# A change to a kernel

A Trainium2 kernel in Tile. Each change is traced through the code before it is run; then its result is given, and at the end why.

## The inputs

From the reference program:

~~~python
D_MODEL = 1024
BATCH = 1
SEQ = 1024
DEPTH = 1
D_MIX = D_MODEL
SC_WIDTH = D_MIX // 4
SC_GROUPS = 4
SC_KERNEL = 3
GDN_WIDTH = D_MIX // 2
GDN_HEADS = 4
GDN_HEAD_DIM = GDN_WIDTH // GDN_HEADS
GDN_CONV = 4
GDN_CHUNK = 64
SB_WIDTH = D_MIX - SC_WIDTH - GDN_WIDTH
SB_HEADS = 4
SB_HEAD_DIM = SB_WIDTH // SB_HEADS
SB_BLOCK = 128
D_FF = 256 * ((8 * D_MODEL // 3 + 255) // 256)
FFN_CONV = 3
NORM_EPS = 1e-6
SPLIT_SIZES = (SC_WIDTH, SC_WIDTH, SC_WIDTH,
               GDN_WIDTH, GDN_WIDTH, GDN_WIDTH, GDN_WIDTH, GDN_HEADS, GDN_HEADS,
               SB_WIDTH, SB_WIDTH, SB_WIDTH)
D_IN_PROJ = 3 * SC_WIDTH + 4 * GDN_WIDTH + 2 * GDN_HEADS + 3 * SB_WIDTH
kernel_name = 'hymba_style_conv_gdn_stickbreaking_hybrid'
_drawn_inputs = setup_inputs
def setup_inputs(seed: int = 0) -> dict:
    key = jax.random.key(seed)
    ks = jax.random.split(key, 16)
    f32 = jnp.float32
    nrm = lambda k, shape: jax.random.normal(k, shape, f32)
    dt = jnp.exp(jax.random.uniform(ks[6], (DEPTH, GDN_HEADS), f32, np.log(1e-3), np.log(1e-1)))
    return {
        'x': nrm(ks[0], (BATCH, SEQ, D_MODEL)),
        'w_norm_mix': 1.0 + 0.02 * nrm(ks[1], (DEPTH, D_MODEL)),
        'w_mix_in': nrm(ks[2], (DEPTH, D_MODEL, D_IN_PROJ)) * D_MODEL ** -0.5,
        'w_sconv': nrm(ks[3], (DEPTH, SC_KERNEL, SC_WIDTH)) * SC_KERNEL ** -0.5,
        'w_gdn_conv': nrm(ks[4], (DEPTH, GDN_CONV, 3 * GDN_WIDTH)) * GDN_CONV ** -0.5,
        'gdn_a_log': jnp.log(jax.random.uniform(ks[5], (DEPTH, GDN_HEADS), f32, 1.0, 16.0)),
        'gdn_dt_bias': dt + jnp.log(-jnp.expm1(-dt)),
        'w_gdn_norm': 1.0 + 0.02 * nrm(ks[7], (DEPTH, GDN_HEAD_DIM)),
        'w_mix_out': nrm(ks[8], (DEPTH, D_MIX, D_MODEL)) * D_MIX ** -0.5,
        'w_norm_ffn': 1.0 + 0.02 * nrm(ks[9], (DEPTH, D_MODEL)),
        'w_ffn_up': nrm(ks[10], (DEPTH, D_MODEL, 2 * D_FF)) * D_MODEL ** -0.5,
        'w_ffn_conv': nrm(ks[11], (DEPTH, FFN_CONV, 2 * D_FF)) * FFN_CONV ** -0.5,
        'w_ffn_down': nrm(ks[12], (DEPTH, D_FF, D_MODEL)) * D_FF ** -0.5,
        'w_norm_final': 1.0 + 0.02 * nrm(ks[13], (D_MODEL,)),
    }
def setup_inputs(seed=0):
    import zlib
    import numpy as np
    out = dict(_drawn_inputs(seed))
    spreads = {}
    factors = {'w_gdn_norm': 7.349, 'w_norm_ffn': 4.347, 'w_norm_final': 2.742}
    for name, (base, spread) in spreads.items():
        noise = np.random.default_rng([zlib.crc32(name.encode()), seed]).standard_normal(out[name].shape)
        drawn = base * np.exp(spread * noise) if base else spread * noise
        out[name] = __import__('jax').numpy.asarray(drawn.astype(out[name].dtype))
    for name, factor in factors.items():
        out[name] = (out[name] * factor).astype(out[name].dtype)
    return out
~~~

## The kernel

This version passes the check below.

~~~python
from contextlib import ExitStack
import concourse.bass as bass
import concourse.tile as tile
from concourse import mybir
from concourse._compat import with_exitstack
from concourse.masks import make_identity
F32 = mybir.dt.float32
F32R = mybir.dt.float32r
AF = mybir.ActivationFunctionType
ALU = mybir.AluOpType
PSUM = bass.MemoryType.PSUM
DRAM = bass.MemoryType.DRAM
P = 128
L = 1024
D = 1024
KT = D // P
NB = L // P
GH = 4
SH = 4
FF = 2816
NF = FF // P
EPS = 1e-6
NEG = -1e30
_OFF = dict(scb=0, scc=256, sch=512, gq=768, gk=1280, gv=1792, gz=2304, gab=2816, sq=2824, sk=3080, sv=3336)
CM = [("sq", 0), ("sk", 0), ("gk", 0), ("gk", 1), ("gk", 2), ("gk", 3), ("gq", 0), ("sq", 1), ("sk", 1),
      ("gq", 1), ("gq", 2), ("gq", 3), ("gv", 0), ("gz", 0), ("gv", 1), ("gv", 2),
      ("gz", 1), ("gv", 3), ("gz", 2), ("gz", 3),
      ("scc", 0), ("sch", 0), ("scc", 1), ("sch", 1), ("scb", 0), ("scb", 1)]
C_WN = 0
C_WG = C_WN + KT
C_SC = C_WG + 1
C_GC = C_SC + 2 * 3
C_FC = C_GC + 12 * 4
C_AL = C_FC + 44 * 3
C_DT = C_AL + 4
C_N = C_DT + 4
X_AT = (1, 3, 4, 5)
R_SB0 = (1.323, 7)
R_GATE = (0.111, 8)
R_SB1 = (1.008, 70)
R_DEC = (0.471, 71)
R_P1 = (0.291, 80)
R_INV = (0.532, 110)
R_REST = (1.728, 155)
R_MO = 1.98
LB = 3
LAG = 3
AHEAD = 8
HP = 10
@with_exitstack
def trunk(ctx: ExitStack, tc: tile.TileContext, xT, x, cst, wcm, wsv, wout, wnf, wup, wdn, wfin, out):
    nc = tc.nc
    sb = ctx.enter_context(tc.tile_pool(name="sb", bufs=1))
    dr = ctx.enter_context(tc.tile_pool(name="dr", bufs=1, space=DRAM))
    BUFS = dict(x8=8, e8=8, at=2, cv=4, s2=9, wr=2, wh=2, wl=2)
    def T(shape, dt, tag, name, bufs=None):
        return sb.tile(shape, dt, tag=tag, name=name, bufs=bufs or BUFS.get(tag, 1))
    def x8(shape, name, dt=F32):
        return T(shape, dt, "x8", name)
    def e8(shape, name, dt=F32):
        return T(shape, dt, "e8", name)
    def cv(name, dt=F32, tag="cv"):
        return T([P, 1024], dt, tag, name)
    def s2(name, dt=F32, shape=(P, 520)):
        return T(list(shape), dt, "s2", name)
    def small(shape, name, bufs=1):
        return T(shape, F32, name, name, bufs=bufs)
    def f32(ap):
        return ap.bitcast(F32)
    def copy(out_, in_, scale=None):
        if scale is None:
            nc.scalar.activation(out_, in_, AF.Copy)
        else:
            nc.scalar.activation(out_, in_, AF.Copy, scale=scale)
    def tt(eng, out_, a, b, op):
        eng.tensor_tensor(out_, a, b, op=op)
    def stt(out_, a, s, b, op0, op1):
        nc.vector.scalar_tensor_tensor(out_, a, s, b, op0=op0, op1=op1)
    mul, add, sub = ALU.mult, ALU.add, ALU.subtract
    ck = small([P, C_N], "ck")
    nc.scalar.dma_start(ck, cst)
    ident = small([P, P], "ident")
    make_identity(nc, ident)
    ones = small([P, P], "ones")
    nc.gpsimd.memset(ones, 1.0)
    negtri = small([P, P], "negtri")
    nc.gpsimd.memset(negtri, -1.0)
    nc.gpsimd.affine_select(negtri, negtri, pattern=[[1, P]], compare_op=ALU.is_ge, fill=0.0, base=0, channel_multiplier=-1)
    maskadd = small([P, P], "maskadd")
    nc.gpsimd.memset(maskadd, 0.0)
    nc.gpsimd.affine_select(maskadd, maskadd, pattern=[[1, P]], compare_op=ALU.is_ge, fill=NEG, base=0, channel_multiplier=-1)
    eps = small([P, 1], "eps")
    nc.gpsimd.memset(eps, EPS)
    kscr = dr.tile([GH, P, L], F32, name="kscr")
    qscr = dr.tile([GH, P, L], F32, name="qscr")
    vscr = dr.tile([GH, P, L], F32, name="vscr")
    zscr = dr.tile([GH, P, L], F32, name="zscr")
    gscr = dr.tile([NB * GH, P], F32, name="gscr")
    yscr = dr.tile([KT, P, L], F32, name="yscr")
    x2scr = dr.tile([NB, P, D], F32, name="x2scr")
    gmid = dr.tile([NF, P, L], F32, name="gmid")
    pp = ctx.enter_context(tc.tile_pool(name="psa", bufs=1, space=PSUM))
    ctx.enter_context(tc.manual_schedule(engines={mybir.EngineType.PE}))
    def mm(name):
        return pp.tile([P, 1024], F32, tag="mm", name=name, bufs=2)
    def ms(name):
        return pp.tile([P, 512], F32, tag="ms", name=name, bufs=4)
    def split_w(raw, shape, name, tags):
        h = T(shape, F32R, tags[0], name + "h")
        l = T(shape, F32R, tags[1], name + "l")
        copy(h, raw)
        tt(nc.gpsimd, l, raw, f32(h), sub)
        return h, l
    def load_w(src, shape, name, tags=("wh", "wl")):
        raw = T(shape, F32, "wr", name)
        nc.sync.dma_start(raw, src)
        return split_w(raw, shape, name, tags)
    xh, xl = [], []
    for i in range(KT // 2):
        xh.append(x8([P, 2, L], f"xh{i}", F32R))
        xl.append(x8([P, 2, L], f"xl{i}", F32R))
    def load_xT(k, parts=1):
        raw = cv(f"xT{k}")
        wn = ck[:, C_WN + k:C_WN + k + 1]
        w = L // parts
        for i in range(parts):
            t = slice(i * w, (i + 1) * w)
            nc.sync.dma_start(raw[:, t], xT[k * P:(k + 1) * P, t])
            h, l = xh[k // 2][:, k % 2, t], xl[k // 2][:, k % 2, t]
            copy(h, raw[:, t], scale=wn)
            stt(l, raw[:, t], wn, f32(h), mul, sub)
    def mm_cm(ps, w_h, w_l, k, first, last):
        for th in range(2):
            nc.tensor.matmul(ps[th], lhsT=w_h, rhs=xh[k // 2][:, k % 2, th * 512:(th + 1) * 512], start=first, stop=False)
        for th in range(2):
            nc.tensor.matmul(ps[th], lhsT=w_h, rhs=xl[k // 2][:, k % 2, th * 512:(th + 1) * 512], start=False, stop=False)
        for th in range(2):
            nc.tensor.matmul(ps[th], lhsT=w_l, rhs=xh[k // 2][:, k % 2, th * 512:(th + 1) * 512], start=False, stop=last)
    ssq = small([P, NB], "ssq")
    def load_x(i):
        xt = e8([P, 2, D], f"xs{i}")
        nc.sync.dma_start(xt, x[2 * i * P:(2 * i + 2) * P, :].rearrange("(a p) d -> p a d", p=P))
        return xt
    def square(i, xt):
        for a in range(2):
            nc.scalar.activation(xt[:, a, :], xt[:, a, :], AF.Square, accum_out=ssq[:, 2 * i + a:2 * i + a + 1])
    rstd = small([P, NB], "rstd")
    rb = T([P, L], F32, "rb", "rb")
    def stats():
        nc.scalar.activation(rstd, ssq, AF.Sqrt, bias=eps, scale=1.0 / D)
        nc.vector.reciprocal(rstd, rstd)
        diag = cv("diag")
        for i in range(NB):
            nc.vector.tensor_scalar(diag[:, i * P:(i + 1) * P], ident, rstd[:, i:i + 1], None, op0=mul)
        for th in range(2):
            pr = ms(f"prb{th}")
            nc.tensor.matmul(pr, lhsT=ones, rhs=diag[:, th * 512:(th + 1) * 512], start=True, stop=True)
            copy(rb[:, th * 512:(th + 1) * 512], pr)
    g1 = [mm("pm0"), mm("pm1")]
    g1b = [ms("pm2a"), ms("pm2b")]
    g1ps = [[g1[0][:, 0:512], g1[0][:, 512:1024]], [g1[1][:, 0:512], g1[1][:, 512:1024]], [g1b[0], g1b[1]]]
    xs = None
    for ks in ((0,), (1,), (2, 3), (4, 5), (6, 7)):
        n = len(ks) * P
        w_h, w_l = load_w(wcm[0:3, :, ks[0] * P:ks[0] * P + n].rearrange("t p k -> p t k"), [P, 3, n], f"wf{ks[0]}", ("at", "at") if ks[-1] == KT - 1 else ("wh", "wl"))
        for kk, k in enumerate(ks):
            load_xT(k, 2 if k == 0 else 1)
            if k == KT - 2:
                square(*xs)
            for t in range(3):
                if k == KT - 1 and t == 1:
                    stats()
                mm_cm(g1ps[t], w_h[:, t, kk * P:(kk + 1) * P], w_l[:, t, kk * P:(kk + 1) * P], k, k == 0, k == KT - 1)
            if k in X_AT:
                if xs is not None:
                    square(*xs)
                xs = (X_AT.index(k), load_x(X_AT.index(k)))
    def scaled(ps, name):
        p = cv(name)
        if len(ps) == 1:
            tt(nc.vector, p, ps[0], rb, mul)
        else:
            for th in range(2):
                s = slice(th * 512, (th + 1) * 512)
                tt(nc.vector, p[:, s], ps[th], rb[:, s], mul)
        return p
    def conv(p, name, w, taps):
        acc = cv(name)
        copy(acc, p, scale=w[:, taps - 1:taps])
        for s in range(1, taps):
            stt(acc[:, s:], p[:, :L - s], w[:, taps - 1 - s:taps - s], acc[:, s:], mul, add)
        return acc
    def silu_to(p, sg, dst):
        nc.scalar.activation(sg, p, AF.Sigmoid)
        tt(nc.gpsimd, p, p, sg, mul)
        nc.sync.dma_start(dst, p)
    qa, ql, kk_ = {}, {}, {}
    scp = {}
    def halves(r):
        return slice(64 * r, 64 * r + 64), slice(64 - 64 * r, 128 - 64 * r)
    def epilogue(kind, j, ps):
        n = f"{kind}{j}"
        if kind == "scb":
            a = scp["conv", j]
            tt(nc.vector, a, ps[0], a, mul)
            nc.sync.dma_start(yscr[j], a)
            return
        finish(kind, j, scaled(ps, "p_" + n))
    def finish(kind, j, p):
        n = f"{kind}{j}"
        if kind in ("gq", "gk", "gv"):
            part = ("gq", "gk", "gv").index(kind)
            c0 = C_GC + (part * 4 + j) * 4
            acc = conv(p, "a_" + n, ck[:, c0:c0 + 4], 4)
            silu_to(acc, p, (qscr, kscr, vscr)[part][j])
        elif kind == "gz":
            sg = cv("s_" + n)
            silu_to(p, sg, zscr[j])
        elif kind == "sq":
            q = qa[j] = e8([P, 2, L], "qa" + n, F32R)
            lo = ql[j] = e8([P, 2, L], "ql" + n, F32R)
            for r in range(2):
                own, oth = halves(r)
                copy(q[own, r, :], p[own])
                copy(q[oth, r, :], p[own])
                tt(nc.gpsimd, lo[own, r, :], p[own], f32(q[own, r, :]), sub)
                copy(lo[oth, r, :], f32(lo[own, r, :]))
        elif kind == "sk":
            a = kk_[j] = e8([P, 2, L], "kk" + n, F32R)
            for r in range(2):
                own, oth = halves(r)
                copy(a[own, r, :], p[own])
                tt(nc.vector, a[oth, r, :], p[own], f32(a[own, r, :]), sub)
        elif kind in ("scc", "sch"):
            scp[kind] = p
            if kind == "sch":
                tt(nc.gpsimd, p, p, scp["scc"], mul)
                c0 = C_SC + j * 3
                a = scp["conv", j] = conv(p, "a_" + n, ck[:, c0:c0 + 3], 3)
                tt(nc.gpsimd, a, a, rb, mul)
    wts = {}
    done = set()
    def get_w(idx):
        if idx not in wts:
            kind, j = CM[idx]
            wts[idx] = load_w(wcm[idx], [P, 1024], f"w{kind}{j}")
        return wts[idx]
    def dense(first, last):
        for idx in range(first, last):
            kind, j = CM[idx]
            w_h, w_l = get_w(idx)
            pt = mm(f"pd{idx}")
            for k in range(KT):
                if k == 1 and idx + 1 < len(CM):
                    get_w(idx + 1)
                mm_cm([pt[:, 0:512], pt[:, 512:1024]], w_h[:, k * P:(k + 1) * P], w_l[:, k * P:(k + 1) * P], k, k == 0, k == KT - 1)
                if k == KT - 1:
                    epilogue(kind, j, [pt])
                    done.add(idx)
                yield
    vst = [e8([P, 4, 512], f"vst{i}", F32R) for i in range(2)]
    gab = small([P, NB, 8], "gab")
    def sv_gab():
        ws = [load_w(wsv[:, 4 * c:4 * c + 4, :], [P, 4, 264], f"wsv{c}") for c in range(2)]
        for i in range(0, NB, 2):
            if i % 4 == 0:
                pvs = [mm(f"psv{i}"), mm(f"psv{i + 1}")]
            half = slice((i % 4 // 2) * 512, (i % 4 // 2) * 512 + 512)
            for a, c in ((0, 0), (1, 0), (0, 1), (1, 1)) if i == NB - 2 else ((0, 0), (0, 1), (1, 0), (1, 1)):
                sv_mm(pvs[a][:, half], ws[c], 4 * c, i + a)
                if c == 1:
                    sv_out(pvs[a][:, half], i + a)
                    if i + a == NB - 1:
                        get_w(3)
                yield
    def sv_mm(pv, w, k0, i):
        t = slice(i * P, (i + 1) * P)
        for k in range(k0, k0 + 4):
            w_h, w_l = w[0][:, k % 4, :], w[1][:, k % 4, :]
            h, l = xh[k // 2][:, k % 2, t], xl[k // 2][:, k % 2, t]
            nc.tensor.matmul(pv[:, 0:264], lhsT=h, rhs=w_h, start=k == 0, stop=False)
            nc.tensor.matmul(pv[:, 0:264], lhsT=h, rhs=w_l, start=False, stop=False)
            nc.tensor.matmul(pv[:, 0:264], lhsT=l, rhs=w_h, start=False, stop=k == KT - 1)
    def sv_out(pv, i):
        r = rstd[:, i:i + 1]
        dst = vst[i // 4][:, i % 4, :].rearrange("p (h two d) -> p h two d", h=SH, two=2)
        src = pv[:, 0:256].rearrange("p (h d) -> p h d", h=SH)
        copy(dst[:, :, 0, :], src, scale=r)
        stt(dst[:, :, 1, :], src, r, f32(dst[:, :, 0, :]), mul, sub)
        copy(gab[:, i, :], pv[:, 256:264], scale=r)
    PIECES = []
    for h in range(SH):
        for tb in range(NB):
            hi = (tb + 1) * P
            while hi > 0:
                lo = max(0, hi - 512)
                PIECES.append((h, tb, lo, hi))
                hi = lo
    sbs = {}
    def sb_a(i):
        h, tb, lo, hi = PIECES[i]
        j, r = h // 2, h % 2
        n, w = (tb + 1) * P, hi - lo
        nm = f"{h}_{tb}_{lo}"
        pz = ms("pz" + nm)
        t = slice(tb * P, (tb + 1) * P)
        nc.tensor.matmul(pz[:, 0:w], lhsT=qa[j][:, r, t], rhs=kk_[j][:, r, lo:hi], start=True, stop=False)
        nc.tensor.matmul(pz[:, 0:w], lhsT=ql[j][:, r, t], rhs=kk_[j][:, r, lo:hi], start=False, stop=True)
        sg, om = s2("sg" + nm), s2("om" + nm)
        nc.scalar.activation(om[:, 0:w], pz[:, 0:w], AF.Sigmoid, scale=-0.125)
        nc.scalar.activation(sg[:, 0:w], pz[:, 0:w], AF.Sigmoid, scale=0.125)
        if hi == n:
            d = slice(w - P, w)
            nc.gpsimd.affine_select(om[:, d], om[:, d], pattern=[[-1, P]], compare_op=ALU.is_gt, fill=1.0, base=0, channel_multiplier=1)
            nc.gpsimd.affine_select(sg[:, d], sg[:, d], pattern=[[-1, P]], compare_op=ALU.is_gt, fill=0.0, base=0, channel_multiplier=1)
            nc.gpsimd.memset(om[:, w:w + 1], 1.0)
            init = 1.0
        else:
            init = sbs[i - 1][1][:, 0:1]
            nc.gpsimd.tensor_copy(om[:, w:w + 1], init)
        nc.vector.tensor_tensor_scan(om[:, 0:w][:, ::-1], om[:, 0:w][:, ::-1], om[:, 0:w][:, ::-1], init, op0=mul, op1=ALU.bypass)
        tt(nc.gpsimd, sg[:, 0:w], sg[:, 0:w], om[:, 1:w + 1], mul)
        sbs[i] = (sg, om)
    def sb_b(i):
        h, tb, lo, hi = PIECES[i]
        nm, w = f"{h}_{tb}_{lo}", hi - lo
        sg = sbs[i][0]
        pa = ms("pa" + nm)
        nb = w // P
        for b in range(nb):
            nc.tensor.transpose(out=pa[:, b * P:(b + 1) * P], in_=sg[:, b * P:(b + 1) * P], identity=ident)
        at = T([P, 4, 2, P], F32R, "at", "at" + nm)
        pav = pa[:, 0:w].rearrange("p (b t) -> p b t", b=nb)
        copy(at[:, 0:nb, 0, :], pav)
        tt(nc.vector, at[:, 0:nb, 1, :], pav, f32(at[:, 0:nb, 0, :]), sub)
        sbs[i] = (at, sbs[i][1])
    def sb_c(i):
        h, tb, lo, hi = PIECES[i]
        j, r = h // 2, h % 2
        own, _ = halves(r)
        n, nb = (tb + 1) * P, (hi - lo) // P
        at = sbs[i][0]
        if hi == n and tb % 2 == 0:
            sbs["po"] = ms(f"po{h}_{tb}")
        po = sbs["po"]
        for b in range(nb):
            s = lo // P + b
            nc.tensor.matmul(po[:, (tb % 2) * 256:(tb % 2) * 256 + 256], lhsT=vst[s // 4][:, s % 4, h * P:(h + 1) * P],
                             rhs=at[:, b, :, :].rearrange("p a t -> p (a t)"),
                             start=hi == n and b == 0, stop=lo == 0 and b == nb - 1)
        if lo == 0 and tb % 2 == 1:
            pv = po.rearrange("p (a two t) -> p a two t", a=2, two=2)
            yb = s2(f"yb{h}_{tb}")[own, 0:256]
            d = yb.rearrange("p (a t) -> p a t", a=2)
            copy(d, pv[0:64, :, 0, :])
            tt(nc.vector, d, pv[0:64, :, 1, :], d, add)
            tt(nc.vector, d, pv[64:128, :, 0, :], d, add)
            tt(nc.vector, d, pv[64:128, :, 1, :], d, add)
            nc.sync.dma_start(yscr[6 + j, own, (tb - 1) * P:(tb + 1) * P], yb)
    def sb_attention(j):
        per = len(PIECES) // 2
        first, last = j * per, (j + 1) * per
        for i in range(first, last + LB + 1):
            if i < last:
                sb_a(i)
            yield
            if first <= i - LB < last:
                sb_b(i - LB)
            yield
            if first <= i - LB - 1 < last:
                sb_c(i - LB - 1)
            yield
    Gc = small([P, NB, GH], "Gc")
    beta = small([P, NB, GH], "beta")
    nke = small([P, NB, GH], "nke")
    br2 = small([P, NB, GH], "br2")
    snk = small([P, NB, GH], "snk")
    egn = small([P, NB, GH], "egn")
    def gdn_gates():
        x1 = small([P, NB, GH], "gx1")
        tt(nc.vector, x1, gab[:, :, 0:4], ck[:, C_DT:C_DT + 4].unsqueeze(1).broadcast_to([P, NB, GH]), add)
        e = small([P, NB, GH], "ge")
        nc.vector.tensor_scalar(e, x1, -1.0, None, op0=mul)
        tt(nc.vector, e, e, x1, ALU.min)
        nc.scalar.activation(e, e, AF.Exp)
        al = small([P, GH], "gal")
        nc.scalar.activation(al, ck[:, C_AL:C_AL + 4], AF.Exp)
        z = small([P, NB, GH], "gz_")
        nc.vector.tensor_scalar(z, e, 2.0, None, op0=add)
        nc.vector.reciprocal(z, z)
        tt(nc.vector, z, z, e, mul)
        z2 = small([P, NB, GH], "gz2")
        tt(nc.vector, z2, z, z, mul)
        pl = small([P, NB, GH], "gpl")
        nc.vector.tensor_scalar(pl, z2, 1.0 / 17, 1.0 / 15, op0=mul, op1=add)
        for c in (13, 11, 9, 7, 5, 3, 1):
            tt(nc.vector, pl, pl, z2, mul)
            nc.vector.tensor_scalar(pl, pl, 1.0 / c, None, op0=add)
        tt(nc.vector, pl, pl, z, mul)
        nc.vector.tensor_scalar(pl, pl, 2.0, None, op0=mul)
        stt(x1, x1, 0.0, pl, ALU.max, add)
        tt(nc.vector, x1, x1, al.unsqueeze(1).broadcast_to([P, NB, GH]), mul)
        nc.scalar.activation(beta, gab[:, :, 4:8], AF.Sigmoid)
        yield
        pg = ms("pG")
        nc.tensor.matmul(pg[:, 0:32], lhsT=negtri, rhs=x1.rearrange("p n h -> p (n h)"), start=True, stop=True)
        copy(Gc.rearrange("p n h -> p (n h)"), pg[:, 0:32])
        yield
        pt = ms("pGt")
        nc.tensor.transpose(out=pt[0:32, 0:P], in_=Gc.rearrange("p n h -> p (n h)"), identity=ident)
        gt = T([32, P], F32, "t64", "gt")
        copy(gt, pt[0:32, 0:P])
        nc.sync.dma_start(gscr, gt)
        yield
    U, Lc, LL, DD = [], [], [], []
    def load_blk(dst, scr, n):
        nc.sync.dma_start(dst, scr[:, :, n * P:(n + 1) * P].rearrange("h p c -> p h c"))
    def v4(t):
        return t[:, 0:512].rearrange("p (h c) -> p h c", h=GH)
    def load_gf(dst, n, m):
        nc.sync.dma_start(dst, gscr[n * GH:(n + m) * GH, :].rearrange("(o h) c -> o (h c)", o=1).broadcast_to([P, m * GH * P]))
    def decay(g, n):
        for h in range(GH):
            stt(g[:, h, :], g[:, h, :], Gc[:, n, h:h + 1], maskadd, sub, ALU.min)
    def bc(ap, m=P):
        return ap.unsqueeze(2).broadcast_to([P, GH, m])
    def decays():
        for n in range(0, NB, 4):
            ut = e8([P, 4, GH, P], f"U{n}")
            U.append(ut)
            load_gf(ut.rearrange("p m h c -> p (m h c)"), n, 4)
            yield
            for m in range(4):
                decay(ut[:, m], n + m)
                yield
            nc.scalar.activation(ut, ut, AF.Exp)
            yield
    def prep1():
        kbs = {}
        def load_k(n):
            kbs[n] = v4(s2(f"kb{n}"))
            load_blk(kbs[n], kscr, n)
        for n in range(NB):
            if n == 0:
                LL.append(e8([P, 2, 1024], "LL"))
                Lc.append(LL[0][:, 0, :].rearrange("p (c u) -> p c u", u=32))
            if n == 0:
                load_k(0)
                yield
            if n + 1 < NB:
                load_k(n + 1)
            kb = kbs[n]
            pg = ms(f"pg{n}")
            for h in range(GH):
                nc.tensor.matmul(pg[:, h * P:(h + 1) * P], lhsT=kb[:, h, :], rhs=kb[:, h, :], start=True, stop=True)
            jk = small([P, P], "jk1")
            for h in range(GH):
                nc.vector.scalar_tensor_tensor(jk, pg[:, h * P:(h + 1) * P], 1.0, ident, op0=mul, op1=mul, accum_out=nke[:, n, h:h + 1])
            nc.vector.tensor_scalar(nke[:, n, :], nke[:, n, :], EPS, None, op0=add)
            rc = small([P, GH], "rc", bufs=2)
            nc.vector.reciprocal(rc, nke[:, n, :])
            tt(nc.vector, br2[:, n, :], rc, beta[:, n, :], mul)
            u = U[n // 4][:, n % 4]
            for h in range(GH):
                stt(u[:, h, :], pg[:, h * P:(h + 1) * P], br2[:, n, h:h + 1], u[:, h, :], mul, mul)
            for q in range(4):
                s = slice(32 * q, 32 * q + 32)
                nc.gpsimd.tensor_copy(Lc[0][s, :, n * GH:(n + 1) * GH].rearrange("p c u -> p u c"), u[s, :, s])
            yield
    def inverse():
        Lf, Xf = LL[0][:, 1, :], cv("Xinv")
        nc.vector.transpose(Lf, LL[0][:, 0, :])
        Lm = Lf.rearrange("p (i k) -> p i k", i=32)
        X = Xf.rearrange("p (i j) -> p i j", i=32)
        nc.gpsimd.memset(Xf, 0.0)
        nc.gpsimd.memset(Xf[:, 0:1024:33], 1.0)
        tmp = s2("iv")
        for k in range(31):
            a, b = 31 - k, k + 1
            t = tmp[:, 0:a * b].rearrange("p (i j) -> p i j", i=a)
            tt(nc.vector, t, Lm[:, k + 1:, k:k + 1].broadcast_to([P, a, b]), X[:, k:k + 1, 0:b].broadcast_to([P, a, b]), mul)
            tt(nc.vector, X[:, k + 1:, 0:b], X[:, k + 1:, 0:b], t, sub)
            if k % 2 == 1:
                yield
        Dc, Dtc = (LL[0][:, i, :].rearrange("p (a b) -> p a b", b=32) for i in range(2))
        DD.extend((Dc, Dtc))
        nc.vector.transpose(Dc.rearrange("p a b -> p (a b)"), X.rearrange("p i j -> p j i"))
        nc.vector.transpose(Dtc.rearrange("p a b -> p (a b)"), Xf)
        yield
    st = {n: {} for n in range(NB)}
    H0, H1 = slice(0, 64), slice(64, 128)
    QB = [(slice(64 * p, 64 * p + 32), slice(64 * p + 32, 64 * p + 64)) for p in range(2)]
    def prep2(n):
        us = slice(n * GH, (n + 1) * GH)
        Dc, Dtc = DD
        u = U[n // 4][:, n % 4]
        Tt = st[n]["Tt"] = v4(cv(f"Tt{n}", tag="at"))
        nc.gpsimd.memset(Tt, 0.0)
        t64 = T([64, GH, 64], F32, "t64", f"t64{n}")
        nc.gpsimd.memset(t64, 0.0)
        dn = T([P, GH, 32], F32, "dn", f"dn{n}")
        nc.gpsimd.tensor_copy(dn, Dc[:, :, us].rearrange("p j u -> p u j"))
        for q in range(4):
            s = slice(32 * q, 32 * q + 32)
            nc.gpsimd.tensor_copy(Tt[s, :, s], Dtc[s, :, us].rearrange("p i u -> p u i"))
            if q < 2:
                nc.gpsimd.tensor_copy(t64[s, :, s], dn[s, :, :])
        yield
        pw = ms(f"pw{n}")
        for a, b in QB:
            for h in range(GH):
                nc.tensor.matmul(pw[b, h * 32:(h + 1) * 32], lhsT=u[a, h, b], rhs=dn[a, h, :], start=True, stop=True)
        w1 = T([P, GH, 32], F32, "w1", f"w1{n}")
        for a, b in QB:
            copy(w1[b], pw[b, 0:128].rearrange("p (h c) -> p h c", h=GH))
        yield
        py = ms(f"py{n}")
        for a, b in QB:
            for h in range(GH):
                nc.tensor.matmul(py[a, h * 32:(h + 1) * 32], lhsT=w1[b, h, :], rhs=Tt[b, h, b], start=True, stop=True)
        b = QB[0][1]
        for h in range(GH):
            nc.tensor.matmul(py[b, h * 32:(h + 1) * 32], lhsT=Tt[b, h, b], rhs=w1[b, h, :], start=True, stop=True)
        pyv = py[:, 0:128].rearrange("p (h c) -> p h c", h=GH)
        copy(t64[b, :, 0:32], pyv[b], scale=-1.0)
        for a, b in QB:
            copy(Tt[a, :, b], pyv[a], scale=-1.0)
        yield
        pw2 = ms(f"pw2{n}")
        for h in range(GH):
            nc.tensor.matmul(pw2[H1, h * 64:(h + 1) * 64], lhsT=u[H0, h, H1], rhs=t64[:, h, :], start=True, stop=True)
        w2 = T([P, GH, 64], F32, "w2", f"w2{n}")
        copy(w2[H1], pw2[H1, 0:256].rearrange("p (h c) -> p h c", h=GH))
        yield
        py2 = ms(f"py2{n}")
        for h in range(GH):
            nc.tensor.matmul(py2[H0, h * 64:(h + 1) * 64], lhsT=w2[H1, h, :], rhs=Tt[H1, h, H1], start=True, stop=True)
        copy(Tt[H0, :, H1], py2[H0, 0:256].rearrange("p (h c) -> p h c", h=GH), scale=-1.0)
        yield
    def prep3(n):
        s = st[n]
        ld = e8([P, 4, GH, P], f"ld{n}")
        kb, qb, vb, zb = (ld[:, i] for i in range(4))
        for dst, scr in ((kb, kscr), (qb, qscr), (vb, vscr), (zb, zscr)):
            load_blk(dst, scr, n)
        m2 = e8([P, 4, GH, P], f"m2{n}")
        at, dec, eg, kd = (m2[:, i] for i in range(4))
        load_gf(dec.rearrange("p h c -> p (h c)"), n, 1)
        nc.scalar.activation(eg, dec, AF.Exp)
        egl = small([P, GH], "egl", bufs=2)
        nc.gpsimd.tensor_copy(egl, eg[:, :, P - 1])
        kds = small([P, GH], "kds", bufs=2)
        tt(nc.vector, kds, dec[:, :, P - 1], Gc[:, n, :], sub)
        nc.scalar.activation(kds, kds, AF.Exp)
        tt(nc.vector, kds, kds, br2[:, n, :], mul)
        decay(dec, n)
        nc.scalar.activation(dec, dec, AF.Exp)
        yield
        pkq = ms(f"pkq{n}")
        for h in range(GH):
            nc.tensor.matmul(pkq[:, h * P:(h + 1) * P], lhsT=kb[:, h, :], rhs=qb[:, h, :], start=True, stop=True)
        for h in range(GH):
            stt(at[:, h, :], pkq[:, h * P:(h + 1) * P], br2[:, n, h:h + 1], dec[:, h, :], mul, mul)
        yield
        pk = ms(f"pk{n}")
        for h in range(GH):
            nc.tensor.transpose(out=pk[:, h * P:(h + 1) * P], in_=kb[:, h, :], identity=ident)
        tt(nc.vector, kd, v4(pk), bc(kds), mul)
        pv = ms(f"pv{n}")
        for h in range(GH):
            nc.tensor.transpose(out=pv[:, h * P:(h + 1) * P], in_=vb[:, h, :], identity=ident)
        tt(nc.vector, vb, v4(pv), bc(snk[:, n, :]), mul)
        yield
        pq = ms(f"pq{n}")
        for h in range(GH):
            nc.tensor.transpose(out=pq[:, h * P:(h + 1) * P], in_=qb[:, h, :], identity=ident)
        nc.scalar.activation(dec, v4(pq), AF.Square)
        tt(nc.gpsimd, qb, qb, eg, mul)
        nq = small([P, GH], "nq", bufs=2)
        nc.vector.tensor_reduce(nq, dec, axis=mybir.AxisListType.X, op=add)
        nc.vector.tensor_scalar(nq, nq, P * EPS, P * EPS * EPS, op0=mul, op1=add)
        s.update(kb=kb, qe=qb, kd=kd, vs=vb, at=at, egl=egl, nq=nq, zb=zb, jk=dec)
        yield
    S = {}
    def chain(n):
        s = st[n]
        if n > 0:
            p1 = ms(f"p1{n}")
            for h in range(GH):
                nc.tensor.matmul(p1[:, h * P:(h + 1) * P], lhsT=s["kb"][:, h, :], rhs=S[n][:, h, :], start=True, stop=True)
            r = v4(s2(f"r{n}"))
            for h in range(GH):
                stt(r[:, h, :], p1[:, h * P:(h + 1) * P], egn[:, n, h:h + 1], s["vs"][:, h, :], mul, add)
            yield
        else:
            r = s["vs"]
        p2 = ms(f"p2{n}")
        for h in range(GH):
            nc.tensor.matmul(p2[:, h * P:(h + 1) * P], lhsT=s["Tt"][:, h, :], rhs=r[:, h, :], start=True, stop=True)
        vn = v4(s2(f"vn{n}"))
        copy(vn, v4(p2))
        if 0 < n < NB - 1:
            sx = v4(s2(f"sx{n}"))
            tt(nc.gpsimd, sx, S[n], bc(s["egl"]), mul)
        yield
        if n < NB - 1:
            p4 = ms(f"p4{n}")
            for h in range(GH):
                nc.tensor.matmul(p4[:, h * P:(h + 1) * P], lhsT=s["kd"][:, h, :], rhs=vn[:, h, :], start=True, stop=True)
            S[n + 1] = v4(s2(f"S{n + 1}"))
            if n > 0:
                tt(nc.vector, S[n + 1], sx, v4(p4), add)
            else:
                copy(S[n + 1], v4(p4))
        po = ms(f"pco{n}")
        for h in range(GH):
            o = po[:, h * P:(h + 1) * P]
            if n > 0:
                nc.tensor.matmul(o, lhsT=s["qe"][:, h, :], rhs=S[n][:, h, :], start=h == 0, stop=False)
                nc.tensor.matmul(o, lhsT=s["at"][:, h, :], rhs=vn[:, h, :], start=False, stop=h == GH - 1)
            else:
                nc.tensor.matmul(o, lhsT=s["at"][:, h, :], rhs=vn[:, h, :], start=True, stop=True)
        nc.scalar.activation(s["jk"], v4(po), AF.Square)
        f = small([P, GH], "fo", bufs=2)
        nc.vector.tensor_reduce(f, s["jk"], axis=mybir.AxisListType.X, op=add)
        stt(f, f, 1.0 / P, s["nq"], mul, add)
        nc.scalar.activation(f, f, AF.Ln)
        nc.scalar.activation(f, f, AF.Exp, scale=-0.5)
        on = s["on"] = v4(s2(f"on{n}"))
        tt(nc.vector, on, v4(po), bc(f), mul)
        yield
    def post(n):
        s = st[n]
        pt = ms(f"pyt{n}")
        for h in range(GH):
            nc.tensor.transpose(out=pt[:, h * P:(h + 1) * P], in_=s["on"][:, h, :], identity=ident)
        y = v4(s2(f"yg{n}"))
        stt(y, v4(pt), ck[:, C_WG:C_WG + 1], s["zb"], mul, mul)
        done.add(("post", n))
        nc.sync.dma_start(yscr[2:6, :, n * P:(n + 1) * P].rearrange("h p c -> p h c"), y)
    def adv(gen, steps=1):
        for _ in range(steps):
            with tc.high_priority(offset=HP):
                if next(gen, "end") == "end":
                    return False
        return True
    def weave(main, *others):
        credit = [0.0] * len(others)
        for step, _ in enumerate(main):
            for i, (g, rate, first) in enumerate(others):
                credit[i] += rate if step >= first else 0
                while credit[i] >= 1:
                    credit[i] -= 1
                    adv(g)
    def chained(*gens):
        for g in gens:
            yield from g
    def after(ready, gen):
        while not ready():
            yield
        yield from gen
    def mark(what):
        done.add(what)
        yield
    def set_log_exp():
        tc.keep_in_program_order(nc.scalar.preload_act_table_set("natural_log_exp_and_others"))
    def gdn_rest():
        while 19 not in done:
            yield
        set_log_exp()
        nc.scalar.activation(snk, nke, AF.Ln)
        nc.scalar.activation(snk, snk, AF.Exp, scale=0.5)
        nc.scalar.activation(egn, Gc, AF.Exp)
        nc.vector.tensor_scalar(egn, egn, -1.0, None, op0=mul)
        yield from prep3(0)
        for n in range(NB):
            c = chain(n)
            nxt = chained(prep2(n + 1), prep3(n + 1)) if n + 1 < NB else iter(())
            alive = True
            while alive:
                alive = adv(c)
                yield
                adv(nxt)
                yield
                adv(nxt)
                yield
            if n > 0:
                post(n - 1)
            yield
            while adv(nxt):
                yield
        yield
        yield
        post(NB - 1)
        yield
    wo = {}
    def load_wo(k):
        t = x8([P, 2, D], f"wo{k}", F32R)
        h, l = t[:, 0, :], t[:, 1, :]
        raw = T([P, D], F32, "wr", f"wor{k}")
        nc.sync.dma_start(raw, wout[k * P:(k + 1) * P, :])
        copy(h, raw)
        tt(nc.gpsimd if k % 2 else nc.vector, l, raw, f32(h), sub)
        wo[k] = (h, l)
    def last_pair():
        idx = (len(CM) - 2, len(CM) - 1)
        pts = [mm(f"pd{i}") for i in idx]
        for k in range(KT):
            for i, pt in zip(idx, pts):
                w_h, w_l = get_w(i)
                mm_cm([pt[:, 0:512], pt[:, 512:1024]], w_h[:, k * P:(k + 1) * P], w_l[:, k * P:(k + 1) * P], k, k == 0, k == KT - 1)
                yield
            if k % 2 == 1 and k < KT - 1:
                load_wo(k - 1)
                load_wo(k)
        for i, pt in zip(idx, pts):
            epilogue(*CM[i], [pt])
        load_wo(KT - 2)
        load_wo(KT - 1)
    early = [(CM[t], scaled([g1[t]] if t < 2 else g1ps[2], f"p_{CM[t][0]}{CM[t][1]}")) for t in range(3)]
    def finish_early():
        for (kind, j), p in early:
            finish(kind, j, p)
            yield
    sb0, sb1 = sb_attention(0), sb_attention(1)
    rest = after(lambda: "t0" in done, gdn_rest())
    weave(chained(sv_gab(), dense(3, len(CM) - 2), last_pair()),
          (finish_early(), 0.5, 1),
          (sb0, *R_SB0),
          (gdn_gates(), *R_GATE),
          (sb1, *R_SB1),
          (decays(), *R_DEC),
          (chained(prep1(), mark("p1")), *R_P1),
          (after(lambda: "p1" in done, chained(inverse(), prep2(0), mark("t0"))), *R_INV),
          (rest, *R_REST))
    wnb = T([P, D], F32, "rb", "wnb")
    nc.sync.dma_start(wnb, wnf.broadcast_to([P, D]))
    mo = {}
    def mo_load(n):
        while ("post", n) not in done:
            assert adv(rest)
        yr = cv(f"yr{n}").rearrange("p (k t) -> p k t", k=KT)
        yl = yr.bitcast(F32R)
        xr = cv(f"xr{n}")
        yh = [s2(f"yh{n}{a}", F32R)[:, 0:512].rearrange("p (k t) -> p k t", k=4) for a in range(2)]
        for lo, hi in ((2, 8), (0, 2)) if n == 0 else ((0, 8),):
            nc.sync.dma_start(yr[:, lo:hi, :], yscr[lo:hi, :, n * P:(n + 1) * P].rearrange("k p t -> p k t"))
            for a in range(2):
                b, e = max(lo, 4 * a), min(hi, 4 * a + 4)
                if b < e:
                    h = yh[a][:, b - 4 * a:e - 4 * a, :]
                    copy(h, yr[:, b:e, :])
                    tt(nc.vector, yl[:, b:e, :], yr[:, b:e, :], f32(h), sub)
        nc.sync.dma_start(xr, x[n * P:(n + 1) * P, :])
        mo[n] = (xr, yh, yl, mm(f"pmo{n}"))
    def mo_mm(n, ks):
        xr, yh, yl, po = mo[n]
        for k in ks:
            h, l = yh[k // 4][:, k % 4, :], yl[:, k, :]
            wh_, wl_ = wo[k]
            first, last = k == (2 if n == 0 else 0), k == (1 if n == 0 else KT - 1)
            for c in range(2):
                nc.tensor.matmul(po[:, c * 512:(c + 1) * 512], lhsT=h, rhs=wh_[:, c * 512:(c + 1) * 512], start=first, stop=False)
            for c in range(2):
                nc.tensor.matmul(po[:, c * 512:(c + 1) * 512], lhsT=h, rhs=wl_[:, c * 512:(c + 1) * 512], start=False, stop=False)
            for c in range(2):
                nc.tensor.matmul(po[:, c * 512:(c + 1) * 512], lhsT=l, rhs=wh_[:, c * 512:(c + 1) * 512], start=False, stop=last)
            yield
    HALF = D // 2
    FAC = {}
    H2_TAG = ("wr", "wr", "wh", "wh", "wl", "wl", "at", "at")
    def mo_ep(n):
        xr, _, _, po = mo[n]
        tt(nc.vector, xr, xr, po, add)
        h2 = cv(f"h2{n}", tag=H2_TAG[n])
        q2 = small([P, 1], "q2", bufs=2)
        nc.scalar.activation(h2, xr, AF.Square, accum_out=q2)
        nc.scalar.activation(q2, q2, AF.Sqrt, bias=eps, scale=1.0 / D)
        nc.vector.reciprocal(q2, q2)
        stt(h2, xr, q2, wnb, mul, mul)
        nc.sync.dma_start(x2scr[n], xr)
        mo[n] = h2
    def factor(what, n, src, tile_of):
        if what not in FAC:
            FAC[what] = [tile_of([P, 4, HALF], f"f{what}{a}", F32R) for a in "hl"]
        ph = ms(f"ph{what}{n}")
        for k in range(4):
            nc.tensor.transpose(out=ph[:, k * P:(k + 1) * P], in_=src[:, k * P:(k + 1) * P], identity=ident)
        t = slice(n * P, (n + 1) * P)
        dh, dl = (f[:, :, t] for f in FAC[what])
        phv = ph.rearrange("p (k t) -> p k t", k=4)
        copy(dh, phv)
        tt(nc.vector, dl, phv, f32(dh), sub)
    LO, HI = slice(0, HALF), slice(HALF, D)
    def mo_tr(n):
        h2 = mo[n]
        if n < NB // 2:
            factor("B11", n, h2[:, LO], e8)
            factor("B21", n, h2[:, HI], e8)
            return
        m = n - NB // 2
        h1 = mo[m]
        tt(nc.gpsimd, h1[:, LO], h2[:, LO], h1[:, LO], sub)
        factor("T1", m, h1[:, LO], e8)
        factor("B22", m, h2[:, HI], e8)
        tt(nc.gpsimd, h2[:, LO], h2[:, HI], h2[:, LO], sub)
        tt(nc.gpsimd, h2[:, HI], h2[:, HI], h1[:, LO], sub)
        tt(nc.gpsimd, h1[:, HI], h1[:, HI], h2[:, HI], sub)
    def mo_late(what, last=None):
        for m in range(NB // 2 - 1) if last is None else (last,):
            h1, h2 = mo[m], mo[m + NB // 2]
            factor(what, m, {"T2": h2[:, HI], "T3": h2[:, LO], "T4": h1[:, HI]}[what], x8)
    raws, ops, acc_of = {}, {}, {}
    OP_TAGS = ("s2",) * 4 + ("wh", "wl", "wr") * 2
    n_ops = [0]
    def op_tile(name):
        tag = OP_TAGS[n_ops[0] % len(OP_TAGS)]
        n_ops[0] += 1
        if tag == "s2":
            return [s2(name + a, F32R)[:, 0:HALF] for a in "hl"]
        t = T([P, 2, HALF], F32R, tag, name)
        return [t[:, 0, :], t[:, 1, :]]
    up_tiles = {}
    def up_load(i):
        if i < NF and i not in raws:
            if i == 0:
                raws[i] = [cv(f"wu{i}{a}") for a in range(2)]
            else:
                if not up_tiles:
                    up_tiles["raw"] = x8([P, 2, D], "wu")
                    up_tiles["sum"] = x8([P, 4, HALF], "ws")
                raws[i] = [up_tiles["raw"][:, a, :] for a in range(2)]
            for a in range(2):
                nc.sync.dma_start(raws[i][a], wup[2 * i + a])
    sums = {}
    def up_sum(i, what):
        if i == 0:
            if not sums:
                t = T([P, 2, HALF], F32, "rb", "ws0")
                sums.update({(0, "S1"): t[:, 0, :], (0, "S2"): t[:, 1, :], (0, "S4"): t[:, 0, :], (0, "S3"): t[:, 1, :]})
            return sums[0, what]
        return up_tiles["sum"][:, ("S1", "S2", "S4", "S3").index(what), :]
    def up_op(i, what):
        up_load(i)
        g, v = raws[i]
        a11, a12, a21, a22 = g[:, LO], g[:, HI], v[:, LO], v[:, HI]
        h, l = op_tile(f"{what}_{i}")
        src = {"A11": a11, "A12": a12, "A22": a22}.get(what)
        if src is None:
            src = up_sum(i, what)
            if what == "S1":
                tt(nc.gpsimd, src, a21, a22, add)
            elif what == "S2":
                tt(nc.vector, src, up_sum(i, "S1"), a11, sub)
            elif what == "S4":
                tt(nc.vector, src, a12, up_sum(i, "S2"), sub)
            else:
                tt(nc.gpsimd, src, a11, a21, sub)
        copy(h, src)
        tt(nc.vector if what != "A22" else nc.gpsimd, l, src, f32(h), sub)
        ops[i, what] = h, l
    def product(o, i, what, fac, first):
        h, l = ops.pop((i, what))
        bh, bl = FAC[fac]
        for k in range(4):
            wk = slice(k * P, (k + 1) * P)
            for j, (w, b) in enumerate(((h, bh), (h, bl), (l, bh))):
                nc.tensor.matmul(o, lhsT=w[:, wk], rhs=b[:, k, :], start=first and k + j == 0, stop=k == 3 and j == 2,
                                 skip_group_check=not first)
    class Pair:
        def __init__(self, i):
            self.i = i
            self.x = mm(f"pu{i}")[:, 0:HALF]
            self.u, self.v = (cv(f"u{a}{i}", tag="at" if i % 2 else "cv") for a in "gv")
        def p1(self):
            product(self.x, self.i, "A11", "B11", True)
            copy(self.u[:, LO], self.x)
        def p2(self):
            y = ms(f"py{self.i}")
            product(y, self.i, "A12", "B21", True)
            tt(nc.vector, self.u[:, LO], y, self.u[:, LO], add)
        def p5(self):
            self.z = ms(f"pz{self.i}")
            product(self.z, self.i, "S1", "T1", True)
            copy(self.v[:, HI], self.z)
        def p6(self):
            product(self.x, self.i, "S2", "T2", False)
            copy(self.u[:, HI], self.x)
        def p3(self):
            product(self.z, self.i, "S4", "B22", False)
            tt(nc.vector, self.u[:, HI], self.z, self.u[:, HI], add)
        def p7(self):
            product(self.x, self.i, "S3", "T3", False)
            tt(nc.vector, self.v[:, HI], self.x, self.v[:, HI], add)
        def p4(self):
            product(self.x, self.i, "A22", "T4", False)
            copy(self.v[:, LO], self.x)
        def conv(self, half):
            src = (self.u, self.v)[half]
            t = 2 * self.i + half
            acc = cv(f"ua{t}")
            w = ck[:, C_FC + t * 3:C_FC + t * 3 + 3]
            copy(acc, src, scale=w[:, 2:3])
            stt(acc[:, 1:], src[:, :L - 1], w[:, 1:2], acc[:, 1:], mul, add)
            stt(acc[:, 2:], src[:, :L - 2], w[:, 0:1], acc[:, 2:], mul, add)
            if half == 0:
                nc.scalar.activation(acc, acc, AF.Silu)
                self.g = acc
            else:
                tt(nc.vector, acc, self.g, acc, mul)
                nc.sync.dma_start(gmid[self.i], acc)
    def out_proj():
        mo_load(0)
        for n in range(NB):
            if n + 1 < NB:
                mo_load(n + 1)
            yield from mo_mm(n, (2, 3, 4, 5, 6, 7, 0, 1) if n == 0 else range(KT))
            mo_ep(n)
            if n > 0:
                mo_tr(n - 1)
    weave(out_proj(), (rest, R_MO, 0))
    SEQ = [(i, w) for i in range(NF) for w in (("A11", "A12", "S1", "S2", "S4", "S3") if i == 0 else ("A11", "S1", "S2", "A12", "S4", "S3")) + ("A22",)]
    used, made = [0], [0]
    def ahead(n=1, far=AHEAD):
        used[0] += n
        while made[0] < min(len(SEQ), used[0] + far):
            up_op(*SEQ[made[0]])
            made[0] += 1
    ahead(0, 4)
    prev = Pair(0)
    prev.p1()
    mo_late("T2")
    prev.p2()
    mo_tr(NB - 1)
    mo_late("T2", NB // 2 - 1)
    mo_late("T3")
    mo_late("T3", NB // 2 - 1)
    mo_late("T4")
    mo_late("T4", NB // 2 - 1)
    ahead(2)
    prev.p5()
    ahead()
    prev.p6()
    ahead()
    prev.p3()
    ahead()
    prev.p7()
    ahead()
    for i in range(1, NF):
        pr = Pair(i)
        pr.p1()
        ahead()
        pr.p5()
        ahead()
        prev.p4()
        ahead()
        prev.conv(0)
        pr.p6()
        ahead()
        prev.conv(1)
        pr.p2()
        ahead()
        pr.p3()
        ahead()
        pr.p7()
        ahead()
        prev = pr
    prev.p4()
    prev.conv(0)
    prev.conv(1)
    wfb = T([P, D], F32, "rb", "wfb")
    nc.sync.dma_start(wfb, wfin.broadcast_to([P, D]))
    q3 = small([P, 2, NB], "q3")
    NG = NF // 2
    def down_load(c, g):
        cs = slice(c * 512, (c + 1) * 512)
        w = load_w(wdn[2 * g * P:(2 * g + 2) * P, cs].rearrange("(f p) e -> p f e", p=P), [P, 2, 512], f"wd{c}_{g}")
        gr = x8([P, 2, L], f"gr{c}_{g}")
        nc.sync.dma_start(gr, gmid[2 * g:2 * g + 2].rearrange("f p t -> p f t"))
        gh, gl = e8([P, 2, L], f"gh{c}_{g}", F32R), e8([P, 2, L], f"gl{c}_{g}", F32R)
        for f in range(2):
            copy(gh[:, f, :], gr[:, f, :])
            tt(nc.vector, gl[:, f, :], gr[:, f, :], f32(gh[:, f, :]), sub)
        return w + (gh, gl)
    def down_mm(o, g, t, ops):
        w_h, w_l, gh, gl = ops
        tk = slice(t * P, (t + 1) * P)
        for f in range(2):
            nc.tensor.matmul(o, lhsT=gh[:, f, tk], rhs=w_h[:, f, :], start=g == 0 and f == 0, stop=False)
            nc.tensor.matmul(o, lhsT=gh[:, f, tk], rhs=w_l[:, f, :], start=False, stop=False)
            nc.tensor.matmul(o, lhsT=gl[:, f, tk], rhs=w_h[:, f, :], start=False, stop=g == NG - 1 and f == 1)
    def x2_load(c):
        for i in range(2):
            x3.append(e8([P, 4, 512], f"x3_{2 * c + i}"))
            nc.sync.dma_start(x3[2 * c + i], x2scr[4 * i:4 * i + 4, :, c * 512:(c + 1) * 512].rearrange("t p d -> p t d"))
    def down_out(c, t, o):
        d = x3[2 * c + t // 4][:, t % 4, :]
        tt(nc.vector, d, o, d, add)
        jk = cv(f"y{c}_{t}")[:, 0:512]
        nc.scalar.activation(jk, d, AF.Square, accum_out=q3[:, c, t:t + 1])
        if c == 0:
            tt(nc.gpsimd, d, d, wfb[:, 0:512], mul)
        else:
            r = small([P, 1], "r3", bufs=4)
            tt(nc.vector, r, q3[:, 0, t:t + 1], q3[:, 1, t:t + 1], add)
            nc.scalar.activation(r, r, AF.Sqrt, bias=eps, scale=1.0 / D)
            nc.vector.reciprocal(r, r)
            e = x3[t // 4][:, t % 4, :]
            copy(e, e, scale=r)
            stt(d, d, r, wfb[:, 512:], mul, mul)
            nc.sync.dma_start(out[t * P:(t + 1) * P, 0:512], e)
            nc.sync.dma_start(out[t * P:(t + 1) * P, 512:], d)
    x3 = []
    def down(c):
        acc = [ms(f"pdm{c}_{t}") for t in range(4)]
        def group(g, t, ops):
            if t == 4 and len(acc) == 4:
                big = [mm(f"pdn{c}_{i}") for i in range(2)]
                acc.extend(big[i % 2][:, (i // 2) * 512:(i // 2 + 1) * 512] for i in range(4))
            down_mm(acc[t], g, t, ops)
        mm_first = (4, 5, 6, 7, 0, 1, 2, 3)
        for g in range(NG - 2):
            ops = down_ops.pop((c, g), None) or down_load(c, g)
            for t in mm_first if c else range(NB):
                group(g, t, ops)
        ops = [down_load(c, g) for g in (NG - 2, NG - 1)]
        for t in range(NB + LAG):
            if t < NB:
                group(NG - 2, mm_first[t], ops[0])
            if t >= LAG:
                u = mm_first[t - LAG]
                group(NG - 1, u, ops[1])
                down_out(c, u, acc[u])
    down_ops = {}
    x2_load(0)
    x2_load(1)
    down(0)
    down(1)
def kernel(x, w_norm_mix, w_mix_in, w_sconv, w_gdn_conv, gdn_a_log, gdn_dt_bias, w_gdn_norm,
           w_mix_out, w_norm_ffn, w_ffn_up, w_ffn_conv, w_ffn_down, w_norm_final):
    import numpy as np
    import concourse.bacc as bacc
    from concourse.bass_utils import run_bass_kernel_spmd
    f = lambda a: np.asarray(a)
    con = np.ascontiguousarray
    xm = con(f(x)[0])
    wi = f(w_mix_in)[0]
    def pack(w, cols):
        return con(np.stack([w[:, c:c + P].reshape(KT, P, P).transpose(1, 0, 2).reshape(P, KT * P) for c in cols]))
    sv = np.concatenate([wi[:, _OFF["sv"]:_OFF["sv"] + 256], wi[:, _OFF["gab"]:_OFF["gab"] + 8]], axis=1)
    rep = lambda a: np.repeat(f(a)[0][None, :], P, axis=0)
    up_cols = [c for i in range(NF) for c in (i * P, FF + i * P)]
    fc = f(w_ffn_conv)[0]
    cst = np.concatenate([
        f(w_norm_mix)[0].reshape(KT, P).T,
        f(w_gdn_norm)[0][:, None],
        f(w_sconv)[0].reshape(3, 2, P).transpose(2, 1, 0).reshape(P, 6),
        f(w_gdn_conv)[0].reshape(4, 12, P).transpose(2, 1, 0).reshape(P, 48),
        np.stack([fc[:, c:c + P].T for c in up_cols], axis=1).reshape(P, 44 * 3),
        rep(gdn_a_log), rep(gdn_dt_bias)], axis=1)
    arrays = dict(
        xT=con(xm.T), x=xm, cst=con(cst),
        wcm=pack(wi, [_OFF[k] + j * P for k, j in CM]),
        wsv=con(sv.reshape(KT, P, 264).transpose(1, 0, 2)),
        wout=con(f(w_mix_out)[0]), wnf=con(f(w_norm_ffn)), wup=pack(f(w_ffn_up)[0], up_cols),
        wdn=con(f(w_ffn_down)[0]), wfin=con(f(w_norm_final)[None, :]))
    nc = bacc.Bacc("TRN2", target_bir_lowering=False, num_devices=1)
    aps = {n: nc.dram_tensor(n + "_in", a.shape, F32, kind="ExternalInput").ap() for n, a in arrays.items()}
    out = nc.dram_tensor("out_dram", (L, D), F32, kind="ExternalOutput").ap()
    with tile.TileContext(nc) as tc:
        trunk(tc, *(aps[n] for n in ("xT", "x", "cst", "wcm", "wsv", "wout", "wnf", "wup", "wdn", "wfin")), out)
    r = run_bass_kernel_spmd(nc, [{n + "_in": a for n, a in arrays.items()}], core_ids=[0])
    return r.results[0]["out_dram"].reshape(1, L, D)
~~~

## The check

Each version is built for the chip and then run in the instruction-level simulator with its race detector on. The run must end, and the outputs must be finite and agree with the reference within bounds. A version can fail by a data race, a semaphore race, a deadlock, NaN or inf, wrong values, a read of memory that it has not written, or a refusal by the build. The simulator fills memory that was never written with NaN and refuses most reads of bytes that still belong to an earlier tile. Tile gives a tile its slot at its first write; tiles of one tag take their slots in the order in which the code first writes them, while other ready work may be reordered; a deadlock over slots is found when the kernel is built. The race detector takes semaphore waits and drains, with what follows from them, as order. Queue order serves between TensorE's matmuls and transposes, except in the row-tile case below; on another engine it does not order a compute instruction's write after an earlier compute instruction's read, whatever the distance. It also counts as data races, when nothing orders them, two engines on one PSUM bank and 32-partition quadrant, reads included; two matmuls from different row tiles of one tiling mode into one bank and quadrant; and two Pool instructions in which different Q7 cores both read or both write the same 16 partitions, the cores being counted from each operand's start partition. A wait on an engine's compute instruction covers its earlier compute instructions. Most reads of SBUF or PSUM bytes last written under another tensor's name are refused, padding included.

## Change 1, to the kernel above

~~~diff
--- before.py
+++ after.py
@@ -34,6 +34,7 @@
 C_AL = C_FC + 44 * 3
 C_DT = C_AL + 4
 C_N = C_DT + 4
+QL_AT = {("gk", 0): 0, ("gq", 1): 1}
 X_AT = (1, 3, 4, 5)
 R_SB0 = (1.323, 7)
 R_GATE = (0.111, 8)
@@ -208,6 +209,11 @@
         finish(kind, j, scaled(ps, "p_" + n))
     def finish(kind, j, p):
         n = f"{kind}{j}"
+        if (kind, j) in QL_AT:
+            lo = ql[QL_AT[kind, j]]
+            for r in range(2):
+                own, oth = halves(r)
+                copy(lo[oth, r, :], f32(lo[own, r, :]))
         if kind in ("gq", "gk", "gv"):
             part = ("gq", "gk", "gv").index(kind)
             c0 = C_GC + (part * 4 + j) * 4
@@ -224,7 +230,6 @@
                 copy(q[own, r, :], p[own])
                 copy(q[oth, r, :], p[own])
                 tt(nc.gpsimd, lo[own, r, :], p[own], f32(q[own, r, :]), sub)
-                copy(lo[oth, r, :], f32(lo[own, r, :]))
         elif kind == "sk":
             a = kk_[j] = e8([P, 2, L], "kk" + n, F32R)
             for r in range(2):
~~~

### Trace

1. The diff, hunk by hunk.
- Hunk 1 adds `QL_AT = {("gk", 0): 0, ("gq", 1): 1}`.
- Hunk 2 adds to the head of `finish` two ScalarE copies `copy(lo[oth, r, :], f32(lo[own, r, :]))` on `ql[0]` or `ql[1]` (tag `e8`, [128, 2, 1024], float32r).
- Hunk 3 removes the same copy from the `sq` branch. No new tile, tag or PSUM bank.

2. Who reads the moved bytes? In `sb_a`: `matmul(pz[:, 0:w], lhsT=ql[j][:, r, t], ...)`, all 128 partitions. The `own` half comes from the GpSimd `tt` in the `sq` branch. The `oth` half comes only from the moved copy: for r = 0, own = 0:64 and oth = 64:128; for r = 1 they swap. Tile derives dependencies from the traced order, so each copy must be traced before the first `sb_a` that reads it.

3. Does `ql[...]` exist when the hook fires? CM indices: 0 sq0, 1 sk0, 2 gk0, 3 gk1, 4 gk2, 5 gk3, 6 gq0, 7 sq1, 8 sk1, 9 gq1. `finish_early` runs 0, 1, 2 in order, and `dense` runs 7 before 9. Both lookups find their key.

4. Main step numbers. `sv_gab` yields 4 × 4 = 16 times: steps 0–15. `dense(3, 24)` yields 8 per index, so index idx covers steps 16 + 8(idx − 3) up to +7. The epilogue is traced before the yield at k = 7. Epilogues: gk1 step 23, gq0 step 47, sq1 step 55, sk1 step 63, gq1 step 71.

5. Pair 0. `finish_early` has rate 0.5 from step 1: credit 0.5 at step 1, 1.0 at step 2 (sq0), then step 4 (sk0), step 6 (gk0). The copies into `ql[0]` are traced at step 6. `R_SB0 = (1.323, 7)` gives its first advance at step 7: `sb_a(0)`. Step 6 precedes step 7, so `ql[0]` is whole by then.

6. Pair 1. `R_SB1 = (1.008, 70)`: in `weave`, `credit[i] += rate if step >= first`. At step 70 the credit is 1.008, so `adv(sb1)` runs after the main yield numbered 70. That yield belongs to idx 9: 16 + 48 = 64 is k = 0, so step 70 is k = 6. `epilogue("gq", 1, ...)` comes with k = 7, step 71. So the first advance of `sb1` is traced one step before the copies.

7. Is the count right? `sv_gab`: i = 0, 2, 4, 6, four (a, c) pairs each, one `yield` per pair, 16. `enumerate(main)` starts at 0. A check against the constants: `R_REST` and `R_MO` do not bind this, but `sb_a` of pair 1 needs `kk_[1]`, made at step 63, and 63 < 70 agrees. No main-side yield is missing: `dense` has a single `yield` per k, after the epilogue.

8. What does that advance do? PIECES per head: tb 0–3 give one piece, tb 4–7 give two, 12 in total; 48 pieces, `per` = 24. `sb_attention(1)` starts at i = 24 and calls `sb_a(24)` before its first `yield`. Piece 24 is h = 2, tb = 0, lo = 0, hi = 128, so j = 1, r = 0. The second matmul reads `ql[1][:, 0, 0:128]`. Partitions 0:64 were written at step 55. Partitions 64:128 have no earlier traced writer in this tile.

9. What order follows? The copy traced at step 71 writes `lo[64:128, 0, :]` after a traced read of those bytes, so it is a write after a read and is made to wait for the matmul. The matmul therefore reads the unwritten half on every schedule. What do those bytes hold? `e8` has 8 slots; allocations before it include xs0–3, vst0–1, qasq0, qlsq0, kksk0: nine tiles, then qasq1 and qlsq1. `vst` 2, qa/ql/kk of pair 0 3 and pair 1 3 fill all eight slots, so the four xs slots are reused. Four slots are fresh when the xs tiles are done, and vst and pair 0 take five first, so `qlsq1` most likely sits on a former xs slot. The bytes then still belong to an earlier tile and the read is refused. Had the slot been fresh, the read would meet never-written bytes.

10. Later pieces. `sb_a(25)` needs the fourth advance, step 73, after the copies. Head 3 (r = 1) comes later still. Only piece 24 is affected.

11. Remaining points. The copy is an `activation` Copy between partition starts 0 and 64, from an fp32 view into float32r, element aligned in SBUF. The `copy(acc, p, ...)` of `conv` comes after it on ScalarE, on a different tile. Its input waits on the GpSimd subtraction through Tile's tracking. Slot order is unchanged, since the GpSimd write stays the first write of `lo`.

12. Weighing. Pair 0 is closed by step 6 < step 7. Pair 1 fails: `sb_a(24)` at step 70 reads partitions 64:128 of `ql[1]` before their writer at step 71. The fault is certain on every schedule. The expected first failure is a refused read of memory not written under that tile.

Verdict before the run: it reads memory that it has not written, or goes out of bounds (chance of passing: 3 in 100).

### Result

The version read memory that it had not written, or went out of bounds.

~~~text
RuntimeError: Attempt to read data for sbuf tensor qlsq1_1473 (id: 174) accessed memory that's potentially conflicting with
  - xs2_252 (line 58, id: 42)
~~~

## Trying a fix

Steps 6, 8 and 9 found this: piece 24 reads `ql[1]`, the message's qlsq1_1473 (id 174), at step 70, before the copies at step 71. The bytes conflict with xs2_252 (id 42), the former e8 tile. The copies must precede step 70; sk1's epilogue is at 63.

~~~diff
--- before.py
+++ after.py
@@ -35,5 +35,5 @@
 C_DT = C_AL + 4
 C_N = C_DT + 4
-QL_AT = {("gk", 0): 0, ("gq", 1): 1}
+QL_AT = {("gk", 0): 0, ("sk", 1): 1}
 X_AT = (1, 3, 4, 5)
 R_SB0 = (1.323, 7)
~~~

For pair 1 the copies are now traced at step 63, after the subtractions of step 55 and before the read at step 70; pair 0 keeps step 6 before step 7. No tile, slot or bank is added, and the first write of `ql[1]` stays where it was. Tile orders the two ScalarE copies after the GpSimd writes. What remains is a small risk of a second fault that the refused read hid. Chance of passing: 96 in 100.

The patched version passed the check.

The run confirms that copies traced at step 63 serve piece 24, and that no second fault lay behind the refused read; the patched version was not run on a chip. The patch cures the fault. It gives up only the later hook at `("gq", 1)`, while the copies stay out of the `sq` branch. Starting `R_SB1` at step 71 would, by the trace's count, also put them before the first read.

## Why change 1 failed

The rule comes from the code and the check: a read is ordered only after writes traced before it, and most reads of bytes still held by an earlier tile are refused. Before the change the copy stood in the `sq` branch, at step 55, ahead of every `sb_a` of the pair.

By the code, a chip would read stale data too: likely squared x values, multiplied by the low half of k in `kk_[1]`. The scores of one piece would shift; by how much was not measured.

The trace in hindsight. Step 6 decided it, with the first advance of `sb1` set against the `gq1` epilogue, and step 8 followed it to the unwritten half. Step 9 guessed which slot `qlsq1` takes, without printed allocator lines; the message settles that it was a former xs slot. The patched version keeps `("gk", 0): 0` and the moved copy, which agrees with steps 5 and 11 in the simulator.

To carry over. When a write is deferred to a later hook in a kernel woven from generators, count the main step at which the hook is traced and compare it with the advance in which each generator first reads those bytes. Within one step, the main generator's code is traced before the advances of the others.
